# A change to a kernel

A Trainium2 kernel in raw Bass. Each change is traced through the code before it is run; then its result is given, and at the end why.

## The inputs

From the reference program:

~~~python
D_MODEL = 1024
BATCH = 1
SEQ = 256
DEPTH = 2
CTX_LEN = 256
GRID_W = 64
HEAD_DIM = 64
N_GROUPS = 4
GROUP_W = D_MODEL // N_GROUPS
MIX_W = N_GROUPS * GROUP_W
HEADS_PER_GROUP = GROUP_W // HEAD_DIM
CHUNK = 128
DIFF_D = HEAD_DIM // 2
NA_ROWS = 8
NA_COLS = 16
NA_QCOLS = 16
NA_KCOLS = 32
N_EXPERTS = 16
EXPERT_FF = D_MODEL
CAPACITY_FACTOR = 2
ROPE_BASE = 10000.0
EPS = 1e-6
DIFF_Q_BLOCK = 128
A_END = 2 * GROUP_W
B_END = A_END + GROUP_W
C_END = B_END + 3 * GROUP_W
IN_W = C_END + 3 * GROUP_W
N_MIXERS = 2
N_LRU_LAYERS = (DEPTH + 1) // 2
N_POOL_LAYERS = DEPTH // 2
D_FF = 11 * D_MODEL // 4
D_RNN = 5 * D_MODEL // 4
LRU_HEADS = 16
LRU_HEAD_DIM = D_RNN // LRU_HEADS
CONV_WIDTH = 4
LRU_C = 8.0
POOL_WINDOWS = (2, 4, 8, 16)
POOL_GROUPS = len(POOL_WINDOWS)
POOL_GROUP_DIM = D_MODEL // POOL_GROUPS
PLE_DIM = 256
RMS_EPS = 1e-6
_drawn_inputs = setup_inputs
def setup_inputs(seed=0):
    out = dict(first_inputs(seed))
    for name, value in second_inputs(seed + 1).items():
        if name != "x":
            out[name + "_2"] = value
    return out
def setup_inputs(seed=0):
    import zlib
    import numpy as np
    out = dict(_drawn_inputs(seed))
    spreads = {}
    factors = {'norm1_g': 5.895,
     'norm2_g': 5.801,
     'head_out_g': 4.436,
     'sgu_b': 199.858,
     'diff_qn_g': 8.0,
     'diff_kn_g': 8.0,
     'diff_lambda': 3.467,
     'na_qn_g': 8.0,
     'na_kn_g': 8.0,
     'na_rpb': 8.0,
     'lru_conv_b_2': 167.872,
     'lru_b_a_2': 200.0,
     'lru_b_x_2': 200.0,
     'pool_b_2': 56.217,
     'ple_norm_2': 194.432,
     'ffn1_norm_2': 8.0,
     'mix_norm_2': 5.462,
     'lru_w_a_2': 41.592,
     'lru_w_x_2': 23.392,
     'lru_a_param_2': 37.936,
     'pool_scale_2': 6.268,
     'ffn2_norm_2': 8.0,
     'lru_w_in_2': 8.0,
     'lru_conv_w_2': 8.0,
     'lru_w_out_2': 8.0,
     'ple_w_gate_2': 2.841}
    for name, (base, spread) in spreads.items():
        noise = np.random.default_rng([zlib.crc32(name.encode()), seed]).standard_normal(out[name].shape)
        drawn = base * np.exp(spread * noise) if base else spread * noise
        out[name] = jnp.asarray(drawn.astype(out[name].dtype))
    for name, factor in factors.items():
        out[name] = (out[name] * factor).astype(out[name].dtype)
    return out
~~~

## The kernel

This version passes the check below. Parts that the changes do not touch are left out, as marked.

~~~python
from contextlib import ExitStack
import math
import numpy as np
import concourse.bass as bass
from concourse import mybir
F32 = mybir.dt.float32
F32R = mybir.dt.float32r
BF16 = mybir.dt.bfloat16
ALU = mybir.AluOpType
ACT = mybir.ActivationFunctionType
AX = mybir.AxisListType.X
P = 128
D = 1024
KT = D // P
N = 256
LAYERS = 2
# ... lines 17 to 23 left out
EXPERTS = 16
CAP = 2 * N // EXPERTS
# ... lines 26 to 51 left out
def columns(parts, name):
    at = 0
    for key, width in parts.items():
        if key == name:
            return slice(at, at + width)
# ... lines 57 to 68 left out
COUNTS = {
# ... lines 70 to 77 left out
    "mix_scaled": 8, "mix_squares_added": 1, "tok_rstd": 1, "logits": 5, "logits_shifted": 1, "logits_exp": 1,
    "h_turned": 8, "h_tok_lead": 8, "h_tok_rest": 8,
# ... lines 80 to 86 stand in the diff
    return COUNTS[name] * layer
LAST_GROUP = 3 * KT
# ... lines 89 to 100 left out
def build(nc, dram, out_t):
    ctx = ExitStack()
    with ctx:
# ... lines 104 to 106 left out
        def sem(name):
            if name not in sems:
                sems[name] = ctx.enter_context(nc.semaphore(name))
            return sems[name]
# ... lines 111 to 116 left out
        x_res = sb("x_res", [P, KT, 2 * N])
# ... lines 118 to 121 left out
        router_sb = sb("router_sb", [P, LAYERS, KT, EXPERTS])
        cond_in = sb("cond_in", [P, KT, 2])
        cond = sb("cond", [P, KT, 32])
        mod = sb("mod", [P, LAYERS, 48, 2])
        gain1 = sb("gain1", [P, KT, 2])
# ... lines 127 to 130 left out
        mean_w = bass.AP(mean_col[:, :].tensor, mean_col[:, :].offset, [list(mean_col[:, :].ap[0]), [0, P]])
        zeros = sb("zeros", [P, P], BF16)
        eps_col = sb("eps_col", [P, 1])
        small = sb("small", [P, 512])
        expand = sb("expand", [64, 4 * P], F32R)
        ps = ctx.enter_context(nc.psum_tensor("ps", [P, 8, 512], F32))
# ... lines 137 to 162 left out
        rstd = part(4096, 4608)
# ... lines 164 to 191 left out
        o_lat, o_ctx = part(6144, 7168), part(7168, 8192)
        def scatter(l):
            at = part(8192, 10240) if l == 0 else part(7168, 8192)
            return at.rearrange("p (s g t) -> p s g t", g=4, t=N)
# ... lines 196 to 258 left out
        def stream(key, *chunks):
# ... lines 260 to 308 left out
        last_user, at = {}, 0
# ... lines 310 to 338 left out
        def halve_lead(act, n, j=None):
            for i in range(steps_of[n]) if j is None else (j,):
                loaded(act, n, i * parts_of[n] // steps_of[n])
                act.wait_ge(weights_used, rest_free[n])
                at = piece(n, i)
                act.activation(halves(n)[0][:, at], slot(n)[:, at], ACT.Copy).then_inc(sem("chunk_lead"), 1)
# ... lines 345 to 356 left out
        def _(sp):
            loaded = sem("setup_loaded")
            sp.dma_start(cond_in[:, :, :], dram["cond_t"]).then_inc(loaded, 16)
            sp.dma_start(x_res[:, :, :], dram["tokens"]).then_inc(loaded, 16)
# ... lines 361 to 380 left out
            def head_tables(l):
                if l > 0:
                    sp.wait_ge(sem("qk_ready"), 2 + before("qk_ready", l - 1))
                    sp.wait_ge(sem("sgu_done"), 1 + before("sgu_done", l - 1))
                    sp.wait_ge(sem("moe_added"), LAST_GROUP + KT + before("moe_added", l - 1))
# ... lines 386 to 422 left out
            for l in range(LAYERS):
# ... lines 424 to 449 left out
                for e in range(EXPERTS):
# ... lines 451 to 487 left out
        def _(pool):
            for l in range(LAYERS):
                if l == 0:
                    pool.wait_ge(sem("setup_loaded"), 16 * 4)
# ... lines 492 to 512 left out
                                       band[:, h % 2:h % 2 + 1], None, ALU.mult).then_inc(sem("d_bands"), 1)
        def squares(i):
            if i == 3:
# ... lines 516 to 527 stand in the diff
        def norm_mean(pe, release, i):
            pe.wait_ge(sem("square_added"), (KT - 2) * (i - 2 * LAYERS + 1))
            pe.wait_ge(sem("norm_squares"), KT * i + KT)
            out = ps[:, mean_bank(i), 0:N]
            release(pe.matmul(out, mean_w, sq_sum, start=True, stop=False))
            pe.matmul(out, mean_w, squares(i)[:, KT - 1, :], start=False, stop=True).then_inc(sem("norm_mean"), 1)
        def mean_bank(i):
            return 4 if i in (2 * LAYERS + 3, 2 * LAYERS + 7, LAST_NORM) else 0
        def norm_squares(act, i, added):
            width = norms[i][0]
            name, start, tiles = added
            for k in range(KT):
# ... lines 540 to 553 stand in the diff
        def lead(act, d, gain):
            act.activation(h_lead[:, d, :], x_res[:, d, 0:N], ACT.Copy, scale=gain(d)).then_inc(sem("norm_led"), 1)
        def rest(dve, i, d, gain):
            dve.wait_ge(sem("norm_led"), KT * sum(in_halves(j) for j in range(i)) + d + 1)
            dve.scalar_tensor_tensor(h_rest[:, d, :], x_res[:, d, 0:N], gain(d), h_lead[:, d, :],
                                     ALU.mult, ALU.subtract).then_inc(sem("norm_halved"), 1)
        def add_square(dve, i, d, order=range(KT)):
            if d in (0, KT - 1):
                return
            dve.wait_ge(sem("norm_squares"), KT * i + d + 1)
            sums = squares(i)[:, order[0], :] if d == 1 else sq_sum
            dve.tensor_tensor(sq_sum, sums, squares(i)[:, order[d], :], ALU.add).then_inc(sem("square_added"), 1)
# ... lines 566 to 571 left out
        def norm_in_lead(act, i, shift, streams=range(2), tiles=range(KT)):
            for s in streams:
                for k in tiles:
                    act.wait_ge(sem("norm_scaled"), scaled_before[i] + KT * s + k + 1)
# ... lines 576 to 582 stand in the diff
        def first_lead(act, s, half):
            for k in range(KT // 2 * half, KT // 2 * half + KT // 2):
                act.wait_ge(sem("norm_scaled"), first_order(s, k) + 1)
                act.activation(in_lead[:, k, N * s:N * s + N], in_exact[:, k, N * s:N * s + N], ACT.Copy)\
                    .then_inc(sem("norm_in_led"), 1)
        def first_factor(dve, link, rs, s):
            at = slice(N * s, N * s + N)
            link(dve.reciprocal(rs[:, at], rs[:, at]))
        def first_scale(dve, link, rs, s, tiles):
            at = slice(N * s, N * s + N)
            for k in tiles:
                ins = dve.tensor_tensor(in_exact[:, k, at], x_res[:, k, at], rs[:, at], ALU.mult)
            link(ins)
        def first_halves(dve, s, half, gain, shift):
            at = slice(N * s, N * s + N)
# ... lines 598 to 602 left out
            for k in tiles:
                dve.tensor_scalar(in_exact[:, k, at], in_exact[:, k, at], gain[:, k, s:s + 1], shift[:, k, s:s + 1],
                                  ALU.mult, ALU.add).then_inc(sem("norm_scaled"), 1)
                dve.wait_ge(sem("norm_scaled"), first_order(s, k) + 1)
# ... lines 607 to 613 stand in the diff
                s, k = todo[j]
                at = slice(N * s, N * s + N)
                dve.wait_ge(sem("norm_in_led"), start + j + 1)
                dve.scalar_tensor_tensor(in_rest[:, k, at], in_exact[:, k, at], shift[:, k, s:s + 1], in_lead[:, k, at],
                                         ALU.add, ALU.subtract).then_inc(sem("norm_in_halved"), 1)
            for j, (s, k) in enumerate(todo):
# ... lines 620 to 625 stand in the diff
                if k == 3 and s == 0 and i:
                    halve_rest(dve, chunk_at["w_in", 1], 1)
                dve.scalar_tensor_tensor(in_exact[:, k, at], x_res[:, k, at], gain[:, k, s:s + 1], rs[:, at],
                                         ALU.mult, ALU.mult).then_inc(sem("norm_scaled"), 1)
                dve.wait_ge(sem("norm_scaled"), scaled_before[i] + j + 1)
                if j and not (i and j == KT):
                    rest(j - 1)
            rest(len(todo) - 1)
        def norm_dve(dve, link, i, rs, gain):
            width = norms[i][0]
            dve.wait_ge(sem("norm_std"), i + 1)
            link(dve.reciprocal(rs[:, 0:width], rs[:, 0:width]))
            norm_tiles(dve, i, rs, gain, range(KT))
# ... lines 639 to 643 left out
        def norm_tiles(dve, i, rs, gain, tiles):
            for k in tiles:
                for s in range(norms[i][1]):
                    lo = s * N
                    dve.scalar_tensor_tensor(h_buf[:, k, lo:lo + N], x_res[:, k, lo:lo + N], gain(k, s),
                                             rs[:, lo:lo + N], ALU.mult, ALU.mult).then_inc(sem("norm_scaled"), 1)
# ... lines 650 to 655 left out
            return (2, 3) if c % 2 else (4, 5)
        def up_banks(c):
# ... lines 658 to 664 stand in the diff
            def release(mm):
                if owed[0]:
                    mm.then_inc(weights_used, owed[0])
                    owed[0] = 0
            def exact(out, a, b, start, stop):
                release(pe.matmul(out, a[0], b[0], start=start, stop=False, skip_group_check=True))
# ... lines 671 to 674 left out
            def stay_busy(bank, times):
                one = zeros[:, :]
                four = bass.AP(one.tensor, one.offset, [list(one.ap[0]), [0, 4], list(one.ap[1])])
                for _ in range(times):
                    pe.matmul(ps[:, bank, :], one, four, start=True, stop=True, skip_group_check=True)
# ... lines 680 to 686 left out
            def wide(bank, w, lo, both, start, stop):
                release(pe.matmul(ps[:, bank, :], w[0][:, lo:lo + P], both, start=start, stop=False, skip_group_check=True))
# ... lines 689 to 694 left out
            def ada_products(step, pieces=range(KT // 2)):
# ... lines 696 to 699 left out
                for k in (2 * i + half for i in pieces for half in range(2)):
                    if k % 2 == 0:
                        chunk(n + k // 2)
                    for j in range(4):
# ... lines 704 to 706 left out
                        if k == 0 and j == 0:
                            release(mm)
# ... lines 709 to 721 left out
            def first_ada_turn(half):
                pe.wait_ge(sem("ada_rows"), half + 1)
                for b in range(2):
                    own = slice(256 * half + P * b, 256 * half + P * b + P)
# ... lines 726 to 732 left out
            def projection(l):
# ... lines 734 to 740 left out
                def job_product(j, k):
                    c, t, lo, width, _ = jobs[j]
                    w = halves(base + c)
                    own = slice(P * t, P * t + P)
# ... lines 745 to 774 left out
                while j < len(jobs):
# ... lines 776 to 781 left out
                    for k in range(KT):
                        if t == 0 and k * parts_of[base + c] % KT == 0:
                            halved_chunk(base + c, k * parts_of[base + c] // KT)
                        if c == 0:
                            pe.wait_ge(sem("norm_in_halved"), KT * (2 + t // 2) + k + 1)
                        for i in group:
# ... lines 788 to 793 stand in the diff
            def fourier_channels(l):
                pe.wait_ge(sem("cs_loaded"), 16 + before("cs_loaded", l))
                tiles = 4 if l == 0 else 2
# ... lines 797 to 829 left out
            def turn_qk(l, which):
# ... lines 831 to 835 left out
                for b in range(4):
                    for t in range(4 if l == 0 or b >= 2 else 2):
                        mm = pe.transpose(ps[:, b, P * t:P * t + P], src[:, t, P * b:P * b + P], ident)
                        if t == 0:
                            release(mm)
# ... lines 841 to 1009 left out
            def token_means(l):
                i = 2 * l + 1
                pe.wait_ge(sem("mix_squares_added"), l + 1)
                pe.wait_ge(sem("norm_squares"), KT * i + KT)
                for t in range(4 if l == 0 else 2):
                    own, out = slice(P * t, P * t + P), ps[:, 7, 64 + t:65 + t]
                    release(pe.matmul(out, squares(i)[:, 0, own], mean_col[:, :], start=True, stop=False))
                    mm = pe.matmul(out, squares(i)[:, KT - 1, own], mean_col[:, :], start=False, stop=True)
                mm.then_inc(sem("norm_mean"), 1)
            def route(l):
                tiles = 4 if l == 0 else 2
                streams = tiles // 2
# ... lines 1022 to 1030 left out
                for t in range(tiles):
                    mm = pe.transpose(ps[0:EXPERTS, 0, P * t:P * t + P], logit[:, EXPERTS * t:EXPERTS * t + EXPERTS], ident)
# ... lines 1033 to 1037 left out
                if l:
                    stay_busy(3, 31)
# ... lines 1040 to 1046 left out
                if l:
                    stay_busy(3, 2)
                gather_half(l, 0)
            def gather_half(l, half):
                streams = 2 if l == 0 else 1
                banks = 4 * streams
                if half:
                    pe.wait_ge(sem("gather_ready"), streams + 1 + before("gather_ready", l))
                    pe.wait_ge(sem("moe_added"), KT + before("moe_added", l))
                    if l:
                        pe.wait_ge(sem("ple_proj_copied"), 4)
                for b in range(banks):
# ... lines 1059 to 1063 left out
                    if half == 0 and pair == 0:
                        if s:
                            pe.wait_ge(sem("h_tok_rest"), 6 + before("h_tok_rest", l))
                            stay_busy(3, 6)
# ... lines 1068 to 1090 left out
            def spread_group(l, s):
# ... lines 1092 to 1094 left out
                    pe.wait_ge(sem("scatter_ready"), s + before("scatter_ready", l))
                for g in range(4):
# ... lines 1097 to 1102 stand in the diff
                for d in range(KT):
                    if KT * g + d >= 4 and moe_bank(l, g, d) >= 4:
                        pe.wait_ge(sem("moe_added"), KT * g + d - 3 + before("moe_added", l))
                    for s in range(streams):
                        mm = pe.matmul(ps[:, moe_bank(l, g, d), N * s:N * s + N], (o_lat, o_ctx)[s][:, P * d:P * d + P],
                                       scatter(l)[:, s, g, :], start=True, stop=True)
                    mm.then_inc(sem("moe_out"), 1)
            def expert_product(out, stationary, c, at, start, stop):
                if c not in home_of:
                    mm = pe.matmul(out, stationary, slot(c)[:, at:at + 512], start=start, stop=stop)
                    release(mm)
# ... lines 1114 to 1120 left out
            def experts(l):
                m = 2 * CAP if l == 0 else CAP
                streams = m // CAP
                hid_t = hid_exp_t[:, 0:8 * m].rearrange("p (j h m) -> p j h m", j=4, h=2)
                for e in range(EXPERTS):
                    g, j = divmod(e, 4)
                    n = expert_chunk(l, e)
                    if e % 8 == 0:
                        pe.wait_ge(sem("picked_act"), 2 * streams * (e // 8 + 1) + before("picked_act", l))
                        pe.wait_ge(sem("picked_dve"), 2 * streams * (e // 8 + 1) + before("picked_dve", l))
                    xe = picked_of(l)[:, e % 8, :, :]
                    for which in range(2):
# ... lines 1133 to 1146 left out
                        if e == 0 and which < streams:
                            spread_group(l, which)
                    if j == 0 and g:
                        scatter_group(l, g - 1)
# ... lines 1151 to 1157 left out
                    if e:
                        pe.wait_ge(sem("o_read"), 2 * e + before("o_read", l))
                    for k in range(KT):
# ... lines 1161 to 1166 left out
                                                k == 0, k == KT - 1)
                        if k % 4 == 3:
# ... lines 1169 to 1175 stand in the diff
                loaded(pe, chunk_at["ple_proj", 0])
                pe.wait_ge(sem("moe_added"), KT + before("moe_added", 1))
# ... lines 1178 to 1185 left out
            def ffn(i, norm):
                n = chunk_at["ffn", i]
                if i == 0:
                    pe.wait_ge(sem("moe_added"), LAST_GROUP + 4 + before("moe_added", 1))
# ... lines 1190 to 1195 left out
                for c in range(PAIRED):
# ... lines 1197 to 1218 left out
                    if c == 0:
                        norm_mean(pe, release, norm)
# ... lines 1221 to 1244 left out
            def pool_map(g):
# ... lines 1246 to 1248 left out
                for t in range(2):
                    for k in (2 * g, 2 * g + 1):
                        mm = pe.matmul(ps[:, 4 + g, N * t:N * t + N], x_res[:, k, P * t:P * t + P],
                                       w[:, GROUP * k:GROUP * k + GROUP], start=k == 2 * g, stop=k == 2 * g + 1)
                        if t == 0:
                            release(mm)
                mm.then_inc(sem("pool_mapped"), 1)
            def pool_means():
                i = POOL_NORM
                pe.wait_ge(sem("square_added"), (KT - 2) * (i - 2 * LAYERS + 1))
                pe.wait_ge(sem("norm_squares"), KT * i + KT)
# ... lines 1260 to 1263 left out
                mm.then_inc(sem("norm_mean"), 1)
            def lru(norm):
# ... lines 1266 to 1324 left out
                stay_busy(1, 9)
# ... lines 1326 to 1338 left out
            def pooling():
                window = slot(chunk_at["pool", 0])[:, KT * GROUP:]
                stay_busy(3, 6)
                for d in range(KT):
# ... lines 1343 to 1345 left out
                    own, at = slice(P * d, P * d + P), WINDOW * g
# ... lines 1347 to 1368 left out
            def ple(l, norm):
# ... lines 1370 to 1383 left out
                norm_mean(pe, release, norm)
# ... lines 1385 to 1392 left out
            pe.wait_ge(sem("setup_made"), SETUP["memsets"])
            stay_busy(5, 38)
# ... lines 1395 to 1400 stand in the diff
                    first_ada_products(0, 1)
                    stay_busy(5, 2)
# ... lines 1403 to 1409 stand in the diff
                turn_qk(l, 0)
                spatial_gating(l)
# ... lines 1412 to 1437 left out
            stay_busy(7, 3)
            for j, d in enumerate(PLE_ORDER):
                pe.wait_ge(sem("norm_squares"), KT * LAST_NORM + j + 1)
                mm = pe.matmul(ps[:, mean_bank(LAST_NORM), 0:N], mean_w, squares(LAST_NORM)[:, d, :], start=j == 0, stop=j == KT - 1)
                if j == 4:
                    stay_busy(7, 4)
            mm.then_inc(sem("norm_mean"), 1)
        @block.scalar
        def _(act):
# ... lines 1447 to 1454 left out
            def first_ada(half):
                act.wait_ge(weights_used, chunk_at["ada", 0] + 2 * half + 2)
                own = slice(256 * half, 256 * half + 256)
# ... lines 1458 to 1471 left out
            def mix_std(lo, hi, width):
                act.activation(mix_ss[:, lo:hi], mix_ss[:, lo:hi], ACT.Sqrt, bias=eps_col[:, 0:1], scale=1.0 / width)\
                    .then_inc(sem("mix_std"), 1)
            def qk_stats(l):
                act.wait_ge(sem("proj_read_act"), 8 + before("proj_read_act", l))
                act.activation(sq_c, qk_c.rearrange("p t f -> p (t f)"), ACT.Square).then_inc(sem("mix_squares"), 1)
                act.wait_ge(sem("mix_sums"), 1 + before("mix_sums", l))
                act.activation(sq_d, qk_d.rearrange("p t f -> p (t f)"), ACT.Square).then_inc(sem("mix_squares"), 1)
# ... lines 1480 to 1482 left out
                halve_lead(act, chunk_at["w_in", l] + 4)
# ... lines 1484 to 1488 left out
            def gate_stats(l):
# ... lines 1490 to 1492 left out
                act.activation(sq_v[:, 0:GROUP * tiles].rearrange("p (t f) -> p t f", t=tiles),
                               gated[:, 0:tiles, GROUP:2 * GROUP], ACT.Square).then_inc(sem("mix_squares"), 1)
# ... lines 1495 to 1507 left out
            def attention_c(l):
                todo = units(l)
                def softmax(u):
# ... lines 1511 to 1517 left out
                    for m in range(2):
                        i = 2 * u + m
                        act.wait_ge(sem("c_max"), i + 1 + before("c_max", l))
                        act.activation(expo[:, weights_at(u) + m, 0:width], ps[:, 2 * (u % 3) + m, 0:width], ACT.Exp,
                                       bias=c_max[:, i:i + 1], accum_out=c_den[:, i:i + 1]).then_inc(sem("c_exp"), 1)
# ... lines 1523 to 1567 left out
            def y_squares(l, piece):
# ... lines 1569 to 1579 left out
                act.activation(y_sq[:, 0:tiles * heads * HEAD].rearrange("p (t f) -> p t f", t=tiles),
                               ycat[:, 0:tiles, lo:lo + heads * HEAD], ACT.Square).then_inc(sem("y_squares"), 1)
            def y_std(l, piece):
# ... lines 1583 to 1586 left out
                act.activation(ss, ss, ACT.Sqrt, bias=eps_col[:, 0:1], scale=1.0 / HEAD).then_inc(sem("y_std"), 1)
# ... lines 1588 to 1593 left out
            def route(l):
                tiles = 4 if l == 0 else 2
                act.wait_ge(sem("norm_mean"), 2 * l + 2)
# ... lines 1597 to 1600 left out
                act.activation(logit[:, 0:EXPERTS * tiles], logit[:, 0:EXPERTS * tiles], ACT.Exp).then_inc(sem("logits_exp"), 1)
# ... lines 1602 to 1619 left out
            def experts(l):
                m = 2 * CAP if l == 0 else CAP
                streams = m // CAP
                act.wait_ge(sem("spread_rows"), streams + before("spread_rows", l))
                for e in range(EXPERTS):
# ... lines 1625 to 1641 left out
                    act.wait_ge(sem("scatter_ready"), streams + before("scatter_ready", l))
                    for s in range(streams):
                        ins = act.activation((o_lat, o_ctx)[s][32 * j:32 * j + 32, 0:512], ps[32 * s:32 * s + 32, 3, :], ACT.Copy)
                    ins.then_inc(sem("o_read"), 1)
# ... lines 1646 to 1691 left out
            def lru():
# ... lines 1693 to 1713 left out
                for o in range(RT):
                    act.wait_ge(sem("lru_square"), o + 1)
                    act.activation(l_r[:, o, :], l_r[:, o, :], ACT.Sqrt).then_inc(sem("lru_mult"), 1)
# ... lines 1717 to 1727 left out
                halve_lead(act, n + 10)
                for d in range(0, KT, 2):
# ... lines 1730 to 1732 left out
                    halve_lead(act, *((n + 11,), (f, 0), (f, 1), (f + 1,))[d // 2])
# ... lines 1734 to 1739 left out
            def pool_biases():
                for d in range(4):
                    act.wait_ge(sem("pool_mapped"), d // 2 + 1)
                    x = x_res[:, d, 0:N]
                    act.activation(x, x, ACT.Identity, bias=pool_bias[:, d:d + 1]).then_inc(sem("pool_biased"), 1)
            def pooling():
                gain = norm_gain("ffn2_norm", 1)
                act.wait_ge(sem("norm_mean"), POOL_NORM + 1)
                act.activation(tok_rstd[:, 0:2], ps[:, 0, 0:2], ACT.Sqrt, bias=eps_col[:, 0:1]).then_inc(sem("norm_std"), 1)
# ... lines 1749 to 1760 left out
                halve_lead(act, chunk_at["ffn", 3] + 1)
# ... lines 1762 to 1766 left out
            def ple(l, norm, gain, following):
                if l:
                    ple_copies(l)
                    halve_lead(act, chunk_at["ple", l] + 1)
                if following:
                    halve_lead(act, following[0])
# ... lines 1773 to 1787 left out
                if not gain:
                    squares_of(2)
                    sigmoid(4)
                    act.activation(exp_table, eps_col[:, 0:1], ACT.Sqrt)
# ... lines 1792 to 1805 left out
                if following:
                    halve_lead(act, following[1])
            act.wait_ge(sem("setup_loaded"), 16 * 4)
            act.wait_ge(sem("cond_ready"), 1)
            act.activation(cond[:, :, 0:2], cond_in[:, :, :], ACT.Silu).then_inc(sem("cond_ready"), 1)
            act.wait_ge(sem("setup_made"), SETUP["memsets"])
# ... lines 1812 to 1818 stand in the diff
                    halve_lead(act, n, 0)
                    norm_act(act, 0, rstd)
                    first_ada(0)
                    first_lead(act, 0, 0)
                    halve_lead(act, n, 1)
# ... lines 1824 to 1826 left out
                    halve_lead(act, n + 1)
                    first_lead(act, 1, 1)
                    projection(l, (0,))
                    halve_lead(act, n + 2)
                    projection(l, (1,))
# ... lines 1832 to 1841 stand in the diff
                    projection(l, (0, 1), range(2, 4))
                halve_lead(act, n + 3)
                if l == 0:
# ... lines 1845 to 1867 left out
                else:
                    act.activation(exp_table, eps_col[:, 0:1], ACT.Sqrt)
# ... lines 1870 to 1873 left out
                halve_lead(act, chunk_at["w_out", l] + 1)
                norm_squares(act, 2 * l + 1, ("mix_added", before("mix_added", l), 1))
                route(l)
                experts(l)
                if l == 0:
                    halve_lead(act, chunk_at["w_in", 1], 0)
            n, gain, start = chunk_at["ffn", 0], norm_gain("ffn1_norm", 0), LAST_GROUP + before("moe_added", 1)
            halve_lead(act, n, 0)
            for d in range(KT):
                act.wait_ge(sem("moe_added"), start + d + 1)
                lead(act, d, gain)
                if d == 1:
                    halve_lead(act, n, 1)
            for d in range(KT):
                square(act, 2 * LAYERS, d)
            halve_lead(act, n + 1)
# ... lines 1890 to 1900 left out
        def _(dve):
# ... lines 1902 to 1911 left out
            def ada_group(step):
# ... lines 1913 to 1915 left out
                bias = vec1[:, l, 16 * i:16 * i + 16].rearrange("p (j b) -> p j b", b=4)
                dst = mod[:, l, 16 * i:16 * i + 16, :].rearrange("p (j b) s -> p j b s", b=4)
                for s in range(2):
                    ins = dve.tensor_tensor(dst[:, :, :, s], turned[:, :, :, s], bias, ALU.add)
# ... lines 1920 to 1923 left out
            def first_ada(half):
# ... lines 1925 to 1927 left out
                for j in range(2):
                    first = KT * j + 4 * half
                    bias = vec1[:, 0, first:first + 4].rearrange("p (i b) -> p i b", b=2)
# ... lines 1931 to 2032 left out
            def attention_c(l):
# ... lines 2034 to 2058 left out
                dve.tensor_copy(shift_rows, ps[0:2, 6, 0:EXPERTS]).then_inc(sem("logits"), 1)
# ... lines 2060 to 2135 left out
            def merge(l):
# ... lines 2137 to 2139 left out
                i, streams = 2 * l + 1, tiles // 2
                for d in range(KT):
                    if d == 2 and parts_of[n] == 2:
                        halve_rest(dve, n, 1)
                    if d >= 2:
                        total = squares(i)[:, 0, 0:P * tiles]
                        dve.wait_ge(sem("norm_squares"), KT * i + d)
# ... lines 2147 to 2162 left out
            def route(l):
                tiles = 4 if l == 0 else 2
                streams = tiles // 2
# ... lines 2166 to 2182 left out
                link(dve.tensor_tensor(lg, raw, bc(tok_rstd[:, 0:tiles], EXPERTS), ALU.mult))
                link(dve.tensor_tensor(by_stream, by_stream, bc_mid(of_shift, 2), ALU.add))
                link(dve.tensor_reduce(r_max[:, 0:tiles], lg, AX, ALU.max))
                dve.tensor_tensor(lg, lg, bc(r_max[:, 0:tiles], EXPERTS), ALU.subtract).then_inc(sem("logits_shifted"), 1)
# ... lines 2187 to 2191 left out
                dve.tensor_tensor(lg, lg, bc(r_sum[:, 0:tiles], EXPERTS), ALU.mult).then_inc(sem("aff"), 1)
# ... lines 2193 to 2195 left out
                for s in range(streams):
                    link(dve.tensor_copy(aff_t[32 * s:32 * s + EXPERTS, :], ps[0:EXPERTS, 0, N * s:N * s + N]))
# ... lines 2198 to 2215 left out
                for s in range(streams):
                    ins = dve.tensor_copy(slot_tokens[:, 2 * s:2 * s + 2, :], turned[:, :, 32 * s:32 * s + EXPERTS])
# ... lines 2218 to 2231 left out
                for s in range(streams):
                    ins = one_hots(8, EXPERTS, s)
                ins.then_inc(sem("gather_ready"), 1)
                for s in range(streams):
                    aff, rows_of = aff_t[32 * s:32 * s + EXPERTS, :], spread_rows[:, s, :, :]
# ... lines 2237 to 2239 left out
                    link(dve.tensor_copy(rows_of[0:EXPERTS, 0, :], aff))
                    link(dve.tensor_copy(rows_of[0:EXPERTS, 1, :], slot_id[32 * s:32 * s + EXPERTS, :]))
                    dve.tensor_tensor(rows_of[32:32 + EXPERTS, 0, :], aff, rows_of[0:EXPERTS, 0, :], ALU.subtract)\
                        .then_inc(sem("spread_rows"), 1)
            def pick(l, half, todo):
                banks = 8 if l == 0 else 4
                for b in todo:
                    dve.wait_ge(sem("gathered"), banks * half + b + 1 + before("gathered", l))
                    out, own = picked_bank(l, b)
                    shift = mod[:, l, 3 * KT + 2 * (b % 4):3 * KT + 2 * (b % 4) + 2, b // 4]
                    dve.tensor_tensor(out, own, bc(bc(shift, 8), CAP), ALU.add).then_inc(sem("picked_dve"), 1)
            def spread_out(l, s):
                dve.wait_ge(sem("aff_copied"), s + 1 + before("aff_copied", l))
                for g in range(4):
                    ins = dve.scalar_tensor_tensor(scatter(l)[:, s, g, :], ps[:, 4 + g, N:2 * N], slot_col, aff_bc[:, g, :],
                                                   ALU.is_equal, ALU.mult)
                ins.then_inc(sem("scatter_ready"), 1)
            def moe_add(l, g, tiles=range(KT)):
                for d in tiles:
                    dve.wait_ge(sem("moe_out"), KT * g + d + 1 + before("moe_out", l))
                    for s in range(2 if l == 0 else 1):
                        x = x_res[:, d, N * s:N * s + N]
# ... lines 2262 to 2267 stand in the diff
                for e in range(EXPERTS):
                    g, j = divmod(e, 4)
# ... lines 2270 to 2276 left out
                    if j == 0 and g:
                        moe_add(l, g - 1)
                    if e == 0 and streams == 2:
# ... lines 2280 to 2282 left out
                    if e == 7:
                        pick(l, 1, range(1, 4 * streams, 2))
                    dve.wait_ge(weights_used, first + 6)
                    dve.wait_ge(sem("scatter_ready"), streams + before("scatter_ready", l))
                    for s in range(streams):
                        ins = dve.tensor_copy((o_lat, o_ctx)[s][32 * j:32 * j + 32, 512:1024],
# ... lines 2289 to 2295 stand in the diff
                bank, up = gate_banks(c)[0], up_banks(c)[0]
                dve.wait_ge(sem("ffn_products_rest"), 2 * done + 1)
# ... lines 2298 to 2310 left out
            def ffn_add(i, d):
                y, x = down_f[:, d % 2, :], x_res[:, d, 0:N]
# ... lines 2313 to 2438 left out
            def pooling():
# ... lines 2440 to 2457 left out
                for d in range(KT):
# ... lines 2459 to 2461 left out
                    x = x_res[:, d, 0:N]
# ... lines 2463 to 2470 left out
            def ple(l, norm, gain, following):
# ... lines 2472 to 2482 left out
                def add(j):
# ... lines 2484 to 2486 left out
                    y, x = gate_f[:, lo:hi, :], x_res[:, lo:hi, 0:N]
# ... lines 2488 to 2516 left out
            link(dve.memset(eps_col[:, :], EPS))
            dve.memset(cond[:, :, :], 0.0).then_inc(sem("cond_ready"), 1)
            dve.memset(zeros[:, :], 0.0).then_inc(sem("setup_made"), 1)
            dve.wait_ge(sem("setup_loaded"), 16 * 4)
            for l in range(LAYERS):
                n = chunk_at["w_in", l]
                if l == 0:
                    shift = mod[:, 0, 0:KT, :]
                    halve_rest(dve, n, 0)
                    dve.wait_ge(sem("norm_std"), 1)
                    first_factor(dve, link, rstd, 0)
                    first_scale(dve, link, rstd, 0, range(KT))
                    first_ada(0)
                    first_halves(dve, 0, 0, gain1, shift)
                    first_factor(dve, link, rstd, 1)
                    first_scale(dve, link, rstd, 1, range(KT // 2))
                    first_halves(dve, 1, 0, gain1, shift)
                    halve_rest(dve, n, 1)
                    first_scale(dve, link, rstd, 1, range(KT // 2, KT))
                    first_ada(1)
                    first_halves(dve, 0, 1, gain1, shift)
                    first_halves(dve, 1, 1, gain1, shift)
                    dve.wait_ge(sem("tables_loaded"), 16 * 4)
                    dve.tensor_copy(expand[:, :], expand_in).then_inc(sem("setup_made"), 1)
                    halve_rest(dve, n + 1)
                    softplus_abs()
# ... lines 2543 to 2549 stand in the diff
                halve_rest(dve, n + 3)
                qk_norms(l)
# ... lines 2552 to 2587 left out
            moe_add(1, 3, range(4))
# ... lines 2589 to 2591 left out
            moe_add(1, 3, range(4, KT))
# ... lines 2593 to 2611 left out
            for k in range(KT):
                ins = dve.tensor_scalar(h_buf[:, k, 0:N], x_res[:, k, 0:N], final[:, k:k + 1], None, ALU.mult)
# ... lines 2614 to 2664 left out
    both = [np.concatenate([feat(a[n + "_2"][l]) for l in range(LAYERS)], 1)
            for n in ("ffn1_norm", "mix_norm", "ffn2_norm", "ple_norm")]
# ... lines 2667 to 2709 left out
        both = [krows(w, 0, 2).reshape(P, -1) for w in (a["ple_w_proj_2"][l], a["p_2"][l, 0].T)]
# ... lines 2711 to 2764 left out
~~~

## The check

Each version is built for the chip and then run in the instruction-level simulator with its race detector on. The run must end, and the outputs must be finite and agree with the reference within bounds. A version can fail by a data race, a semaphore race, a deadlock, NaN or inf, wrong values, a read of memory that it has not written, or a refusal by the build. The simulator fills memory that was never written with NaN and refuses most reads of bytes that still belong to an earlier tile. The race detector takes semaphore waits and drains, with what follows from them, as order. Queue order serves between TensorE's matmuls and transposes, except in the row-tile case below; on another engine it does not order a compute instruction's write after an earlier compute instruction's read, whatever the distance. It also counts as data races, when nothing orders them, two engines on one PSUM bank and 32-partition quadrant, reads included; two matmuls from different row tiles of one tiling mode into one bank and quadrant; and two Pool instructions in which different Q7 cores both read or both write the same 16 partitions, the cores being counted from each operand's start partition. A wait on an engine's compute instruction covers its earlier compute instructions. Most reads of SBUF or PSUM bytes last written under another tensor's name are refused, padding included.

## Change 1, to the kernel above

~~~diff
--- before.py
+++ after.py
@@ -80,7 +80,7 @@
     "aff": 1, "route_turned": 2, "slots": 1, "spread_rows": 2, "spread": 2, "aff_copied": 2,
     "gather_ready": 3, "scatter_ready": 2, "gathered": 16, "picked_act": 8, "picked_dve": 8,
     "exp_silu": 16, "exp_hid": 16, "exp_turned": 16, "exp_hid_t": 16, "o_read": 32,
-    "moe_out": 32, "moe_added": 32,
+    "moe_out": 40, "moe_added": 40,
 }
 SETUP = {"memsets": 1, "expand": 2, "lru_abs": 3, "lru_rate": 4}
 def before(name, layer):
@@ -516,12 +516,19 @@
                 return part(0, 2048).rearrange("p (k t) -> p k t", k=KT)
             return part(0, 4096).rearrange("p (k t) -> p k t", k=KT) if i < 4 else \
                 part(2560, 4608).rearrange("p (k t) -> p k t", k=KT)
-        def norm_pe(pe, release, i):
+        def norm_pe(pe, release, i, streams=(0,)):
             width = 2 * N if i == 0 else N
-            for lo in range(0, 2 * N, width):
+            for lo in (N * s for s in streams):
                 for k in range(KT):
-                    pe.wait_ge(sem("norm_squares"), KT * i + k + 1)
-                    mm = pe.matmul(ps[:, 7 if lo else 0, lo:lo + width], mean_w, squares(i)[:, k, lo:lo + width], start=k == 0, stop=k == KT - 1)
+                    if i and lo == 0:
+                        pe.wait_ge(sem("latent_mean_and_std"), k + 1)
+                        if k == 0:
+                            pe.wait_ge(sem("moe_added"), LAST_GROUP + 5)
+                    else:
+                        pe.wait_ge(sem("norm_squares"), KT * i + k + 1)
+                        if lo and k == 0:
+                            pe.wait_ge(sem("moe_added"), LAST_GROUP + KT + 2)
+                    mm = pe.matmul(ps[:, 4 if lo else 0, lo:lo + width], mean_w, squares(i)[:, k, lo:lo + width], start=k == 0, stop=k == KT - 1)
                     if k == 0:
                         release(mm)
                 mm.then_inc(sem("latent_mean_and_std" if i and lo == 0 else "norm_mean"), 1)
@@ -540,14 +547,20 @@
                 if k % tiles == 0:
                     act.wait_ge(sem(name), start + k // tiles + 1)
                 act.activation(squares(i)[:, k, 0:width], x_res[:, k, 0:width], ACT.Square).then_inc(sem("norm_squares"), 1)
+        def stream_squares(act, stream):
+            at = slice(N * stream, N * stream + N)
+            for k in range(KT):
+                act.wait_ge(sem("moe_added"), LAST_GROUP + KT * stream + k + 1)
+                act.activation(squares(2)[:, k, at], x_res[:, k, at], ACT.Square)\
+                    .then_inc(sem("norm_squares" if stream else "latent_mean_and_std"), 1)
         def norm_act(act, i, rs):
             width = norms[i][0]
             act.wait_ge(sem("norm_mean"), i + 1)
             act.activation(rs[:, 0:width], ps[:, mean_bank(i), 0:width], ACT.Sqrt, bias=eps_col[:, 0:1]).then_inc(sem("norm_std"), 1)
         def norm_act_by_stream(act, i, rs, stream):
-            act.wait_ge(*((sem("latent_mean_and_std"), 1) if stream == 0 else (sem("norm_mean"), i + 1)))
+            act.wait_ge(*((sem("latent_mean_and_std"), KT + 1) if stream == 0 else (sem("norm_mean"), i + 1)))
             at = slice(N * stream, N * stream + N)
-            act.activation(rs[:, at], ps[:, 7 * stream, at], ACT.Sqrt, bias=eps_col[:, 0:1])\
+            act.activation(rs[:, at], ps[:, 4 * stream, at], ACT.Sqrt, bias=eps_col[:, 0:1])\
                 .then_inc(sem("norm_std" if stream else "latent_mean_and_std"), 1)
         def square(act, i, d):
             act.activation(squares(i)[:, d, :], x_res[:, d, 0:N], ACT.Square).then_inc(sem("norm_squares"), 1)
@@ -576,7 +589,7 @@
                     act.activation(in_lead[:, k, N * s:N * s + N], in_exact[:, k, N * s:N * s + N], ACT.Identity,
                                    bias=shift[:, k, s:s + 1]).then_inc(sem("norm_in_led"), 1)
         def norm_factors(dve, link, i, rs):
-            dve.wait_ge(sem("latent_mean_and_std"), 2)
+            dve.wait_ge(sem("latent_mean_and_std"), KT + 2)
             link(dve.reciprocal(rs[:, 0:N], rs[:, 0:N]))
         def first_order(s, k):
             return 2 * KT // 2 * (k // (KT // 2)) + KT // 2 * s + k % (KT // 2)
@@ -607,7 +620,7 @@
                 if k > tiles[0]:
                     rest(k - 1)
             rest(tiles[-1])
-        def norm_in_dve(dve, link, i, rs, gain, shift):
+        def norm_in_dve(dve, link, i, rs, gain, shift, context_add):
             todo = [(s, k) for s in range(2) for k in range(KT)]
             start = 2 * KT * (i // 2)
             def rest(j):
@@ -620,6 +633,7 @@
                 at = slice(N * s, N * s + N)
                 if k == 0 and s == 1 and i:
                     rest(j - 1)
+                    context_add()
                     halve_rest(dve, chunk_at["w_in", 1] + 1)
                     dve.wait_ge(sem("norm_std"), i + 1)
                     link(dve.reciprocal(rs[:, at], rs[:, at]))
@@ -658,7 +672,9 @@
             return (0, 1) if c % 2 else (6, 7)
         Y_BANKS, MIX_BANKS = (1, 2, 0, 4, 3, 7, 1, 2), (5, 6, 1, 2, 3, 4, 5, 6)
         def moe_bank(l, g, d):
-            return (4 + d) % 8 if l and g == 3 else 4 + d % 4
+            return (4 + d) % 8 if g == 3 else 4 + d % 4
+        def context_out(d):
+            return ps[:, 4 + d // 2, N * (d % 2):N * (d % 2) + N]
         @block.tensor
         def _(pe):
             owed = [0]
@@ -788,6 +804,8 @@
                             mm = job_product(i, k)
                             if k == KT - 1:
                                 mm.then_inc(sem("proj_done"), 1)
+                    if l and j == 0:
+                        norm_pe(pe, release, 2, (1,))
                     j = group[-1] + 1
                     if c not in [a[0] for a in jobs[j:]]:
                         owed[0] += 1
@@ -1097,6 +1115,17 @@
                     mm = pe.matmul(ps[:, 4 + g, :], expand[:, P * g:P * g + P],
                                    spread_rows[0:64, s, :, :].rearrange("p w t -> p (w t)"), start=True, stop=True)
                 mm.then_inc(sem("spread"), 1)
+            def scatter_last(s):
+                if s == 0:
+                    pe.wait_ge(sem("o_read"), 2 * EXPERTS)
+                for d in range(KT):
+                    if s == 0 and d < 4:
+                        pe.wait_ge(sem("moe_added"), LAST_GROUP + d - 3)
+                    if s and d % 2 == 0:
+                        pe.wait_ge(sem("moe_added"), LAST_GROUP + d // 2 + 1)
+                    out = context_out(d) if s else ps[:, moe_bank(0, 3, d), 0:N]
+                    pe.matmul(out, (o_lat, o_ctx)[s][:, P * d:P * d + P], scatter(0)[:, s, 3, :], start=True, stop=True)\
+                        .then_inc(sem("moe_out"), 1)
             def scatter_group(l, g):
                 streams = 2 if l == 0 else 1
                 pe.wait_ge(sem("o_read"), 2 * (4 * g + 4) + before("o_read", l))
@@ -1169,7 +1198,10 @@
                             mm.then_inc(weights_used, 1)
                     if l and e == EARLY_PLE:
                         early_ple()
-                scatter_group(l, 3)
+                if l == 0:
+                    scatter_last(0)
+                else:
+                    scatter_group(l, 3)
             def early_ple():
                 w = slot(chunk_at["ple_proj", 0])
                 p = w[:, 2 * D:2 * D + 2 * N].rearrange("p (k t) -> p k t", k=2)
@@ -1395,6 +1427,8 @@
             pe.wait_ge(sem("setup_loaded"), 16 * 4)
             for l in range(LAYERS):
                 norm_pe(pe, release, 2 * l)
+                if l:
+                    scatter_last(1)
                 if l == 0:
                     first_ada_products(0, 0)
                     stay_busy(5, 6)
@@ -1403,7 +1437,7 @@
                     first_ada_turn(0)
                     stay_busy(5, 9)
                 else:
-                    stay_busy(6, 4)
+                    stay_busy(3, 2)
                 projection(l)
                 if l == 0:
                     pe.wait_ge(sem("tables_loaded"), 16 * 4)
@@ -1812,7 +1846,9 @@
             for l in range(LAYERS):
                 if l:
                     act.activation(exp_table, eps_col[:, 0:1], ACT.Sqrt)
-                norm_squares(act, 2 * l, ("moe_added", LAST_GROUP + before("moe_added", l - 1), 1) if l else ("setup_loaded", 16 * 4 - 1, KT))
+                    stream_squares(act, 0)
+                else:
+                    norm_squares(act, 0, ("setup_loaded", 16 * 4 - 1, KT))
                 n, shift = chunk_at["w_in", l], mod[:, l, 0:KT, :]
                 if l == 0:
                     act.activation(exp_table, eps_col[:, 0:1], ACT.Sqrt)
@@ -1832,10 +1868,11 @@
                 else:
                     norm_act_by_stream(act, 2, rstd, 0)
                     halve_lead(act, n, 1)
-                    norm_in_lead(act, 2, shift, (0,), range(2))
+                    norm_in_lead(act, 2, shift, (0,))
+                    halve_lead(act, n + 1, 0)
+                    stream_squares(act, 1)
+                    halve_lead(act, n + 1, 1)
                     norm_act_by_stream(act, 2, rstd, 1)
-                    norm_in_lead(act, 2, shift, (0,), range(2, KT))
-                    halve_lead(act, n + 1)
                     norm_in_lead(act, 2, shift, (1,))
                     projection(l, (0, 1), range(2))
                     halve_lead(act, n + 2)
@@ -2262,6 +2299,18 @@
                         ins = dve.scalar_tensor_tensor(x, ps[:, moe_bank(l, g, d), N * s:N * s + N], mod[:, l, 5 * KT + d, s:s + 1], x,
                                                        ALU.mult, ALU.add)
                     ins.then_inc(sem("moe_added"), 1)
+            def last_latent_add():
+                for d in range(KT):
+                    dve.wait_ge(sem("moe_out"), LAST_GROUP + d + 1)
+                    x = x_res[:, d, 0:N]
+                    dve.scalar_tensor_tensor(x, ps[:, moe_bank(0, 3, d), 0:N], mod[:, 0, 5 * KT + d, 0:1], x, ALU.mult, ALU.add)\
+                        .then_inc(sem("moe_added"), 1)
+            def last_context_add():
+                for d in range(KT):
+                    dve.wait_ge(sem("moe_out"), LAST_GROUP + KT + 2 * (d // 2) + 2)
+                    x = x_res[:, d, N:2 * N]
+                    dve.scalar_tensor_tensor(x, context_out(d), mod[:, 0, 5 * KT + d, 1:2], x, ALU.mult, ALU.add)\
+                        .then_inc(sem("moe_added"), 1)
             def experts(l):
                 m = 2 * CAP if l == 0 else CAP
                 streams = m // CAP
@@ -2289,7 +2338,7 @@
                                               ps[m + 32 * s:m + 32 * s + 32, 3, :])
                     ins.then_inc(sem("o_read"), 1)
                 if l == 0:
-                    moe_add(l, 3)
+                    last_latent_add()
             def ffn_evict(i, c):
                 done = PAIRED * i + c
                 gates, hidden = silu_f[:, c % 2, :, :], hid_f[:, c % 2, :, :]
@@ -2543,7 +2592,7 @@
                 else:
                     gains(l, 0)
                     norm_factors(dve, link, 2, rstd)
-                    norm_in_dve(dve, link, 2 * l, rstd, gain1, mod[:, l, 0:KT, :])
+                    norm_in_dve(dve, link, 2 * l, rstd, gain1, mod[:, l, 0:KT, :], last_context_add)
                 head_gains(l)
                 row_constants(l)
                 halve_rest(dve, n + 2)
~~~

### Trace

1. Hunks in order.
 - `COUNTS`: `moe_out` and `moe_added` go from 32 to 40.
 - `norm_pe`: a `streams` argument; stream 1 moves from bank 7 to bank 4; new waits on `latent_mean_and_std` and `moe_added`.
 - `stream_squares`: new on ACT. `norm_act_by_stream` now waits for 9 and reads bank `4 * stream`.
 - `norm_factors`: waits for 10 instead of 2.
 - `norm_in_dve`: calls `context_add` between the streams.
 - `moe_bank`: group 3 spans eight banks in both layers. `context_out` uses banks 4 to 7.
 - `projection`: `norm_pe(..., 2, (1,))` follows the first job group of layer 1.
 - `scatter_last`: new on PE, once per stream. `stay_busy(6, 4)` becomes `stay_busy(3, 2)`.
 - ACT order: all eight stream 0 leads, half of chunk n+1, context squares, the other half, then the second square root.
 - DVE: `last_latent_add` and `last_context_add`.

2. Counts. Layer 0 groups 0 to 2 give 24. `last_latent_add` brings `moe_added` to 32 and `last_context_add` to 40. `moe_out` goes 24, 32, 40. `before(name, 1)` is 40, so layer 1's waits start from the right base.

3. `latent_mean_and_std` now has three increments sources. ACT's eight squares give 1 to 8, PE's last mean matmul gives 9, and ACT's square root gives 10. PE waits for 1 to 8 before its own increment, ACT waits for `KT + 1` = 9, and DVE waits for `KT + 2` = 10. Can another increment meet one of these waits early? PE cannot add before 8, and ACT cannot add its tenth before 9. The chain is strict.

4. `norm_squares` before norm 2 is 16. Only `stream_squares(act, 1)` adds there, giving 17 to 24, which is what `KT * i + k + 1` asks for. `norm_mean` stands at 2 after the first route, and the stream 1 mean makes it 3, as `i + 1` requires. For i = 0 the loop takes lo = 0 with width 512 in bank 0 and increments `norm_mean` once.

5. Latent banks. Group 3, d = 0 goes to bank 4, last read as group 2, d = 4, whose add is number 21; the wait is 24 + 0 - 3 = 21. d = 3 waits for 24. d = 4 to 7 go to banks 0 to 3. Bank 3 held the down products read by ACT and DVE; `pe.wait_ge(sem("o_read"), 2 * EXPERTS)` waits for all 32 reads. Banks 0 to 2 held expert products whose exact lines are left out; their readers feed the hidden values that the down product consumes, and those precede `o_read`. The same waits order DVE's group 2 write of x tile d before its group 3 read.

6. Latent mean in bank 0. It last held d = 4, whose add is number 29, and the wait is `LAST_GROUP + 5` = 29. k = 7 waits for ACT square 8, which waited for `moe_added` 32. After this mean PE is therefore ordered after every latent add, bank 3's included, so `stay_busy(3, 2)` meets no reader.

7. Context products. d = 0 and 1 fill the two halves of bank 4, and d = 6 and 7 those of bank 7. DVE waits for 32 + 2*(d//2) + 2: 34 for d = 0, 36 for d = 3, 40 for d = 7. It never reads a bank whose second half is still being written. Does the second `start=True` harm the first half? The Trainium skill says that it clears bits over the bank but not data, and neither product accumulates further. Nothing is lost.

8. Context mean in bank 4. `moe_added` >= 34 covers the reads for d = 0 and 1, and 24 on `norm_squares` covers all 40 adds. ACT reads columns 256 to 511 of bank 4, where PE wrote. The job group before it runs while DVE may still read banks 4 to 7. Its bank choice is in left-out lines, so neither overlap nor its absence is shown.

9. Is there a cycle? PE issues the latent mean, the context products and the first job group. The latter needs `norm_in_halved` 17 to 24. ACT gives all eight stream 0 leads before it squares the context, and DVE runs `rest(7)` before `context_add()`. DVE then waits only for products already issued ahead of the projection. ACT's context squares follow these adds, then PE's mean, then `norm_std` 3. DVE's whole `halve_rest` of chunk n+1 needs ACT's second half, which waits for context adds already done. `halve_lead(act, n + 1, 0)` formerly stood before the stream 1 leads too, so it does not need chunk n fully used. The chain ends. Two steps for chunk n+1 are assumed; `steps_of` is left out.

10. x context. DVE writes it in the add, ACT squares it after each count, and DVE reads it for stream 1 after `norm_std` 3, which follows every add. The same-engine write and read are thus joined by semaphores.

11. Lifetime. PE now reads `o_ctx` (7168 to 8192) and `scatter(0)[:, 1, 3]` (9984 to 10240) after `moe_added` 32. Who may write there? `squares(2)` is 0 to 4096 and `rstd` 4096 to 4608, both clear. The places of `in_exact`, `in_lead` and `in_rest` are left out, and their stream 0 writes are not ordered after the context products.

12. `head_tables(1)` still waits for `LAST_GROUP + KT` = 32, formerly the end of the whole MoE and now only of its latent half. If its tables land on `o_ctx` or that scatter slice, the DMA would race with PE. Its destinations are left out, so the suspicion stays open. It is the largest risk here.

13. Operands are legal: PSUM is read by ACT and DVE, each DVE op has one PSUM tensor, and each matmul stays in one bank.

14. Weighing. Every printed count, bank and wait closes. The open places are the unchanged wait of 32 in `head_tables`, the hidden placement of the input halves, and the first job group's banks; each would give a data race. The riskiest shown access, the context mean in bank 4, is closed by `pe.wait_ge(sem("moe_added"), LAST_GROUP + KT + 2)`. The printed lines show no certain fault, so a pass is forecast narrowly, with a data race as the alternative.

Verdict before the run: it passes the check (chance of passing: 56 in 100).

### Result

The version passed the check. It also gave the right result on a Trainium2 chip.

## Why change 1 passed

A near version failed with a data race:

~~~text
PsumBankConflict: PSUM bank conflict (core 0): PE WRITE(ps) and the earlier DVE READ(ps) both use PSUM bank 7, partitions 0-31, and nothing orders them: the earlier instruction is DVE instruction #567 and engine PE is only synchronized with DVE instructions through #560.
[cut]
~~~

From that version to this one:

~~~diff
--- before.py
+++ after.py
@@ -527,5 +527,7 @@
                     else:
                         pe.wait_ge(sem("norm_squares"), KT * i + k + 1)
-                    mm = pe.matmul(ps[:, 7 if lo else 0, lo:lo + width], mean_w, squares(i)[:, k, lo:lo + width], start=k == 0, stop=k == KT - 1)
+                        if lo and k == 0:
+                            pe.wait_ge(sem("moe_added"), LAST_GROUP + KT + 2)
+                    mm = pe.matmul(ps[:, 4 if lo else 0, lo:lo + width], mean_w, squares(i)[:, k, lo:lo + width], start=k == 0, stop=k == KT - 1)
                     if k == 0:
                         release(mm)
@@ -559,5 +561,5 @@
             act.wait_ge(*((sem("latent_mean_and_std"), KT + 1) if stream == 0 else (sem("norm_mean"), i + 1)))
             at = slice(N * stream, N * stream + N)
-            act.activation(rs[:, at], ps[:, 7 * stream, at], ACT.Sqrt, bias=eps_col[:, 0:1])\
+            act.activation(rs[:, at], ps[:, 4 * stream, at], ACT.Sqrt, bias=eps_col[:, 0:1])\
                 .then_inc(sem("norm_std" if stream else "latent_mean_and_std"), 1)
         def square(act, i, d):
~~~

The weakest place is the stream 1 mean. It is a PE write into a bank of `context_out`, issued while DVE may still be reading those banks; the banks of the job group before it are in left-out lines. The near version wrote it into bank 7 behind only `norm_squares`. At k = 0 that wait is 17, and the ACT square behind it waited for `moe_added` 33, so only the context add d = 0 was ordered. Bank 7 holds d = 6 and 7, read by the last two adds.

The message says this: PE writes bank 7, the DVE read is #567, and PE is synchronized only through #560. The gap of seven likely spans the adds d = 0 to d = 7, though the ids are not named.

This version moves the mean to bank 4, which holds d = 0 and 1, and adds `pe.wait_ge(sem("moe_added"), LAST_GROUP + KT + 2)`. That is 34: both reads of bank 4 are done before k = 0 writes. ACT reads the same place through `4 * stream`. Later adds use banks 5 to 7. The deciding rule is the checker's, shown by the message: one bank and quadrant, two engines, no order. The PSUM page of the Trainium skill has the same hazard on silicon.

The trace in hindsight. Steps 8 and 14 decided it, by the wait of 34 for bank 4. Step 8 does not spell out that at k = 0 `norm_squares` gives only 17, hence `moe_added` 33; the 24 it cites holds only for k = 7. That gap is what the near version shows. The doubts of steps 8, 11 and 12 (banks of the first job group, placement of the input halves, `head_tables` waiting for 32) rested on left-out lines; the pass under the race detector settles them for the checker. Steps 5 and 9 also leaned on unseen lines or on an assumption, for banks 0 to 2 and for `steps_of`.

To carry over. When a matmul chain starts on partial progress of another engine, compute what its first wait guarantees, not its last, and check that the bank it writes had its final read inside that count.
